# A change to a kernel

A Trainium2 kernel in raw Bass. Each change is traced through the code before it is run; then its result is given, and at the end why.

## The inputs

From the reference program:

~~~python
D_MODEL = 2048
BATCH = 1
SEQ = 256
DEPTH = 1
DEC_BATCH = 8
DEC_SEQ = 8
PAST_LEN = 256
PAGE_SIZE = 128
HEAD_DIM = 128
N_HEADS = D_MODEL // HEAD_DIM
N_ATT_HEADS = N_HEADS // 2
N_GDN_HEADS = N_HEADS - N_ATT_HEADS
W_ATT = N_ATT_HEADS * HEAD_DIM
W_GDN = N_GDN_HEADS * HEAD_DIM
D_IN = 3 * W_ATT + 4 * W_GDN + 2 * N_GDN_HEADS
MOBA_BLOCK = 256
MOBA_TOP_K = 3
Q_CHUNK = 16
GDN_CONV = 4
GDN_CHUNK = 64
D_FF = 256 * ((8 * D_MODEL // 3 + 255) // 256)
FFN_CONV = 3
NUM_BUCKETS = 32
MAX_DISTANCE = 128
EPS = 1e-6
NEG = -1e30
kernel_name = 'hymba_gdn_moba_convffn_step'
_drawn_inputs = setup_inputs
def setup_inputs(seed: int = 0) -> dict:
    key = jax.random.key(seed)
    ks = jax.random.split(key, 24)
    f32 = jnp.float32
    n_pages = PAST_LEN // PAGE_SIZE
    n_pool = (5 * DEC_BATCH * n_pages + 3) // 4
    def nrm(k, shape, s):
        return jax.random.normal(k, shape, f32) * s
    page_table = jax.random.permutation(ks[4], n_pool)[:DEC_BATCH * n_pages].reshape(DEC_BATCH, n_pages).astype(jnp.int32)
    dt = jnp.exp(jax.random.uniform(ks[12], (DEPTH, N_GDN_HEADS), f32, math.log(1e-3), math.log(1e-1)))
    return {
        'x_prompt': nrm(ks[0], (BATCH, SEQ, D_MODEL), 1.0),
        'x_sample': nrm(ks[1], (DEC_BATCH, DEC_SEQ, D_MODEL), 1.0),
        'cache_k': nrm(ks[2], (DEPTH, n_pool, PAGE_SIZE, N_ATT_HEADS, HEAD_DIM), 1.0),
        'cache_v': nrm(ks[3], (DEPTH, n_pool, PAGE_SIZE, N_ATT_HEADS, HEAD_DIM), 1.0),
        'page_table': page_table,
        'state_gdn': nrm(ks[5], (DEPTH, DEC_BATCH, N_GDN_HEADS, HEAD_DIM, HEAD_DIM), 0.1),
        'state_gdn_conv': nrm(ks[6], (DEPTH, DEC_BATCH, GDN_CONV - 1, 3 * W_GDN), 1.0),
        'state_ffn_conv': nrm(ks[7], (DEPTH, DEC_BATCH, FFN_CONV - 1, 2 * D_FF), 1.0),
        'rms_mix_w': 1.0 + nrm(ks[8], (DEPTH, D_MODEL), 0.02),
        'w_in': nrm(ks[9], (DEPTH, D_MODEL, D_IN), D_MODEL ** -0.5),
        'gdn_conv_w': nrm(ks[10], (DEPTH, GDN_CONV, 3 * W_GDN), GDN_CONV ** -0.5),
        'gdn_a_log': jnp.log(jax.random.uniform(ks[11], (DEPTH, N_GDN_HEADS), f32, 1.0, 16.0)),
        'gdn_dt_bias': dt + jnp.log(-jnp.expm1(-dt)),
        'gdn_norm_w': 1.0 + nrm(ks[13], (DEPTH, HEAD_DIM), 0.02),
        'w_out': nrm(ks[14], (DEPTH, D_MODEL, D_MODEL), D_MODEL ** -0.5),
        'rms_ffn_w': 1.0 + nrm(ks[15], (DEPTH, D_MODEL), 0.02),
        'w_up': nrm(ks[16], (DEPTH, D_MODEL, 2 * D_FF), D_MODEL ** -0.5),
        'ffn_conv_w': nrm(ks[17], (DEPTH, FFN_CONV, 2 * D_FF), FFN_CONV ** -0.5),
        'ffn_conv_b': nrm(ks[18], (DEPTH, 2 * D_FF), 0.02),
        'w_down': nrm(ks[19], (DEPTH, D_FF, D_MODEL), D_FF ** -0.5),
        'rel_bias': nrm(ks[20], (NUM_BUCKETS, N_ATT_HEADS), 0.5),
        'final_norm_w': 1.0 + nrm(ks[21], (D_MODEL,), 0.02),
    }
def setup_inputs(seed=0):
    import zlib
    import numpy as np
    out = dict(_drawn_inputs(seed))
    spreads = {}
    factors = {'gdn_norm_w': 6.364, 'rms_ffn_w': 2.745, 'ffn_conv_b': 4.121, 'final_norm_w': 2.765}
    for name, (base, spread) in spreads.items():
        noise = np.random.default_rng([zlib.crc32(name.encode()), seed]).standard_normal(out[name].shape)
        drawn = base * np.exp(spread * noise) if base else spread * noise
        out[name] = jnp.asarray(drawn.astype(out[name].dtype))
    for name, factor in factors.items():
        out[name] = (out[name] * factor).astype(out[name].dtype)
    return out
~~~

## The kernel

This version passes the check below. Parts that the changes do not touch are left out, as marked.

~~~python
import math
import numpy as np
import concourse.bass as bass
from concourse import mybir
F32 = mybir.dt.float32
F32R = mybir.dt.float32r
I32 = mybir.dt.int32
ACT = mybir.ActivationFunctionType
ALU = mybir.AluOpType
AX = mybir.AxisListType
P = 128
DM = 2048
KT = DM // P
SEQ, DB, DT = 256, 8, 8
NS = DB * DT
# ... lines 16 to 31 left out
def constants():
    i = np.arange(P)
    c, r = i[None, :], i[:, None]
    parts = {
# ... lines 36 to 44 left out
        "batch": (r // DT == np.arange(DB)[None, :]),
# ... lines 46 to 79 left out
    for name, pairs, per in PHASES:
# ... lines 81 to 115 left out
def scalar_steps():
    return [("P", "ab"), ("V", "ab"), ("P", "abt"), ("V", "sc1"), ("A", "sc2"), ("V", "sc3"), ("P", "cum"),
            ("V", "sc4"), ("A", "sc5")]
STATE_HEADS = (1, 2, 3, 0)
STATE_SLOTS = (1, 2, 0, 1)
def decay_steps(k):
    return [("V", "gt", *k), ("P", "cg", *k), ("V", "dm", *k), ("A", "de", *k), ("V", "dc", *k)]
def gdn_steps(g):
    decay = decay_steps((g, 0))
    s = decay[:1] + [("A", "qs", g, 0), ("P", "nr", g, 0), ("V", "ss", g, 0), ("G", "rn", g, 0)] + decay[1:]
    tail = []
    for u in (0, 1, 2):
        k, nxt = (g, u), (g, u + 1)
        if k == (1, 2):
            s += [("P", "gs"), ("A", "gs"), ("G", "gs"), ("G", "hk", 0)]
        s += [("P", "kk", *k)]
        if u < 2:
            s += [("A", "qs", *nxt)]
# ... lines 134 to 148 left out
        if u == 0:
            beside[4] = beside.pop(2) + beside[4]
        if u == 1:
            beside[2] += [("G", "zv", g)]
        states = [[], [("P", "sh", g, 0), ("G", "si", g, 3)], [("P", "sh", g, 1)],
                  [("P", "sh", g, 2)], [("P", "sh", g, 3)]] if u == 2 else []
        turn_at = 4 if u == 1 else 2
        for l in unit_levels(u):
            s += [("P", "pl", *k, l)] + (tail[1:2] if l == turn_at else []) + [("A", "pl", *k, l)] + (states.pop(0) if states else [])
            if u < 2 and l != unit_levels(u)[-1]:
                s += [("G", "mk", *k, 2 * l)]
            s += (tail[2:] if l == turn_at else []) + [("P", "dx", *k, l), ("V", "dx", *k, l)] + (states.pop(0) if states else [])
            s += beside.get(l, [])
        s += [x for part in states for x in part]
        if u < 2:
            s += [("G", "xd", *k), ("P", "ph", *k), ("A", "ph", *k), ("P", "dh", *k), ("V", "dh", *k),
                  ("P", "pf", *k), ("V", "dg", *k), ("A", "pf", *k), ("P", "df", *k), ("V", "df", *k)]
        if u == 1:
            s += [("P", "ks", *k), ("V", "ks", *k)]
        if u == 2:
            s += [("V", "ks", *k)]
        s += [("P", "u", *k), ("A", "u", *k), ("P", "os", *k), ("A", "o", *k)]
        if u < 2:
            s += [("V", "st", *k)]
            if u == 1:
                s += [("G", "so", g, 4)]
        if u:
            s += [("V", "oc", *k), ("A", "oq", *k)]
        if u == 2:
            s += [("V", "um", g, 0)]
        s += [("V", "o1", *k), ("G", "or", *k)]
        tail = [("V", "o2", *k), ("P", "ot", *k), ("V", "oz", *k)]
    for j in range(4):
        s += [("P", "us", g, j)] + ([("V", "um", g, j + 1)] if j < 3 else [])
        s += [("V", "us", g, j), ("G", "so", g, j)] + ([("G", "s2", g)] if j == 1 else [])
    return s + tail
# ... lines 185 to 195 stand in the diff
            s += [("P", "S", g, h + 1), ("V", "S", g, h + 1)]
        s += [("V", "N", g, h), ("P", "T", g, h), ("A", "T", g, h)] + ([("A", "E", g, h + 1)] if h < 3 else [])
        s += [("P", "O", g, h), ("A", "O", g, h)]
    s += [("P", "kt", g, 0), ("G", "qz", g), ("A", "kt", g, 0), ("V", "kt", g, 0), ("V", "qz", g, 0)]
    soft = []
    for q in range(2):
# ... lines 202 to 208 stand in the diff
            soft = soft[3:]
            if b == 3:
                s += [("V", "SS", g, 0), ("V", "qz", g, 1), ("A", "SE", g, 0), ("V", "SN", g, 0)]
                soft = [("P", "PT", g, 0), ("A", "PT", g, 0), None,
                        ("P", "PV", g, 0), ("A", "PV", g, 0), None,
                        ("P", "OT", g, 0), ("A", "OT", g, 0), None]
            s = [x for x in s if x]
            if ("P", "PV", g, 0) in s and ("G", "pv", g, 4) not in s:
                s += [("G", "pv", g, 4 + j) for j in range(4)]
    s += [("V", "SS", g, 1), ("A", "SE", g, 1), ("V", "SN", g, 1), ("P", "PT", g, 1), ("A", "PT", g, 1), ("P", "PV", g, 1),
          ("A", "PV", g, 1), ("P", "OT", g, 1), ("A", "OT", g, 1)]
    return s
def ffn_param_steps():
    s = []
    for r in range(5):
        s += [("P", "fp", r), ("A", "fp", r)]
    return s
LENGTH = {
# ... lines 227 to 233 stand in the diff
    "G": {"rn": 0, "or": 0, "so": 0, "si": 0, "s2": 0, "gs": 0, "zm": 0, "zv": 0, "kv": 0, "pk": 0, "pv": 0, "hk": 100, "mk": 9, "xd": 0, "qz": 0},
}
AHEAD = {"P": 0, "A": -1, "V": -1, "G": -4}
PACE = {"P": 0.85, "A": 1, "V": 1, "G": 1}
SPREAD = {"delta": 1.4, "attention": 1.25}
PARTS = 4
LO_LATER = 8
EARLY_A = ("hk", "hb", "pk", "pv", "kv")
def gdn_first(x, start):
    if x[2:4] in ((0, 0), (1, 0)):
        if x[1] in ("qs", "nr", "gt", "kk"):
            return start + 19
        if x[1] == "tv":
            return start + 27
    return start + 34 if x[1] == "oz" else 0
def schedule():
    slots = {(c, r): [] for c in range(-1, NC1) for r in range(PARTS)}
    slots[-1, 0] = setup_steps()
    slots[0, 2] += quarter_turns(2)
    slots[1, 1] += quarter_turns(3)
    for t in range(3):
        slots[1 + t, 0] += row_root_steps(t)
    slots[3, 1] += late_setup_steps()
    slots[4, 0] += [("A", "alog"), ("V", "wab"), ("V", "di")]
    slots[ROOT_AT, 1] += [("P", "root"), ("V", "root")]
    chain = [(x, ROOT_AT + 1) for x in scalar_steps()]
    chain += [(x, gdn_first(x, FIRST["g0"])) for x in gdn_steps(0)]
    chain += [(x, gdn_first(x, FIRST["g1"])) for x in gdn_steps(1)]
    def att_first(x, early, start, second):
        if x[1] in EARLY_A:
            return early
        return second if x[1] in ("PT", "PV", "OT") and x[3] == 1 else start
    chain += [(x, att_first(x, FIRST["a0"] + 18, FIRST["a1"] + 2, FIRST["a1"] + 19)) for x in att_steps(0)]
    chain += [(x, FIRST["wg"] + 1) for x in (("A", "ma", 0), ("V", "ma", 0))]
    chain += [(x, att_first(x, FIRST["a1"] + 20, FIRST["wg"] + 2, FIRST["wa0"] + 3)) for x in att_steps(1)]
    order = [x for x, _ in chain]
    attention = set(att_steps(0) + att_steps(1))
    def length(x):
        if x == ("G", "hk", 0):
# ... lines 273 to 276 left out
    for c in range(NC1):
        for r in range(PARTS):
            at += 40 / PARTS
            while i < len(chain):
                x, first = chain[i]
                if first > c or ready > at:
                    break
                slots[c, r].append(x)
                if x[0] == "P":
                    at += length(x)
                    ready = at + AHEAD["P"]
                else:
                    ready = max(ready, at) + length(x) + AHEAD[x[0]]
                i += 1
                while i < len(chain) and chain[i][0][0] != "P" and chain[i][1] <= c:
                    x = chain[i][0]
                    slots[c, r].append(x)
                    ready += length(x) + AHEAD[x[0]]
                    i += 1
            for until, last in ((FIRST["a0"] + 3, ("G", "so", 0, 3)), (FIRST["a1"] + 3, ("G", "so", 1, 3)),
                                (FIRST["wa1"] - 1, chain[-1][0])):
                end = order.index(last) + 1
                if (c, r) == (until, 0 if until < FIRST["wg"] else PARTS - 1) and i < end:
                    slots[c, r] += order[i:end]
                    i = end
                    ready = at
    for g in range(2):
        slots[FIRST["wg"] - 5 + 2 * g, PARTS - 1] += [("A", "mg", g), ("V", "mg", g)]
    slots[FIRST["wa0"] + 1, 0].append(("A", "fload"))
    slots[FIRST["wa1"] - 1, PARTS - 1] += [("A", "ma", 1), ("V", "ma", 1), ("G", "fz")]
    steps = ffn_param_steps()
    for n in range(5):
        slots[FIRST["wa1"] + 1 + n, 0] += steps[2 * n:2 * n + 2]
    return slots
SLOTS = schedule()
TRANSFERS = {"si", "s2", "so", "gs", "hk", "kv", "pk", "pv"}
def tallies():
# ... lines 314 to 320 stand in the diff
    return at
TALLY = tallies()
NGA = 28
NB = FT // 4
NLOOP = (NB - 1) // 2
NROWS = 3
def before_group(g):
    return ("V", "us", 0, 3) if g else ("A", "rb")
def wa_pair(c):
    return c - FIRST["wa1"] if FIRST["wa1"] <= c < NC1 else None
def block_start(blk):
    if isinstance(blk, int) and blk == 0:
        return NC1
    return blk * 24 + (NC1 + 16 - 24)
def down_start(blk):
    return blk * 24 + (NC1 + 16 + 16) if not (isinstance(blk, int) and blk == NB - 1) else NC1 + 16 + 24 * (NB - 1)
def heads(ap, n):
    return ap[:, 0:4 * n].rearrange("p (h n) -> p h n", h=4)
def build(nc, I, O):
    base = -(-nc.sbuf_base // 64) * 64
    top = nc.sbuf_usable_end
    class Span:
        def __init__(self, at):
            self.at = at
        def put(self, name, shape, dt=F32):
            size = 4 * int(np.prod(shape[1:]))
            t = nc.alloc_sbuf_tensor_at(name, shape, dt, offset=self.at)
            self.at += -(-size // 64) * 64
            assert self.at <= top, (name, self.at - top)
            return t
    sp_ = Span(base)
    raw = sp_.put("w_raw", [P, RING, CQ, CC])
    whi = sp_.put("w_hi", [P, RING, CQ, CC], F32R)
    wlo = sp_.put("w_lo", [P, RING, CQ, CC], F32R)
    xres = sp_.put("x_res", [P, KT, TOK])
    yo_at = sp_.at
    xhi = sp_.put("x_hi", [P, KT, TOK], F32R)
# ... lines 358 to 361 left out
    ptab = sp_.put("page_table_row", [1, 16], I32)
# ... lines 363 to 382 left out
    S = m.put("state", [P, 4, P])
# ... lines 384 to 388 left out
    ssm = m.put("state_s", [P, 2, DB, P])
# ... lines 390 to 392 left out
    prevT = m.put("prev_t", [P, DB * 3, 24])
    gnew = m.put("gdn_new", [P, 27, 24])
    ssm2 = nc.alloc_sbuf_tensor_at("state_s2", [P, DB, P], F32, offset=xx_at)
# ... lines 396 to 422 left out
    kp = a.put("k_pages", [P, 2, 2, 4, P])
    vp_at = a.at
    vp = a.put("v_pages", [P, 4, 2, 4, P])
    hk = nc.alloc_sbuf_tensor_at("hankel", [P, 4, 2 * P], F32, offset=vp_at + 3 * 4096)
# ... lines 427 to 446 left out
    n_pool = I["cache_k"].shape[1]
    rb_dram = nc.dram_tensor("rb_scratch", (NH, 3 * P), F32, kind="Internal").ap()
    psA = nc.alloc_psum_tensor("ps_proj", [P, 4, 512], F32)
# ... lines 450 to 456 left out
    for name, n in (("ssx", 3), ("rsx", 3), ("mh", 8), ("dtb", 8), ("alog", 8), ("ab", 48), ("sa", 24), ("sb", 24),
# ... lines 458 to 475 left out
    def f_sample(kind, j):
        return facc[:, kind, j, 258:338].rearrange("p (b s) -> p b s", b=DB)[:, :, 0:DT]
    def sample_of_acc(j):
        return acc[:, j, 259:347].rearrange("p (b s) -> p b s", b=DB)[:, :, 0:DT]
# ... lines 480 to 487 left out
    done = {"P": sem("pe_step"), "V": sem("dve_step"), "A": sem("act_step"), "G": sem("pool_step")}
    link_sem = {"V": sem("dve_link"), "A": sem("act_link"), "G": sem("pool_link")}
# ... lines 490 to 493 left out
    ab_in, pt_in = sem("ab_in"), sem("page_table_in")
    rb_out, hk_in, kv_out = sem("rb_out"), sem("hankel_in"), [sem(f"kv_out{i}") for i in range(2)]
    pk_in = [sem(f"k_pages_in{i}") for i in range(2)]
    s_in, s_out = ([sem(f"{k}{i}") for i in range(3)] for k in ("state_in", "state_out"))
    pv_in = [sem(f"v_pages_in{j}") for j in range(4)]
    st_out, gs_out, fl_in = sem("stateP_out"), sem("gnew_out"), sem("ffn_rows_in")
# ... lines 500 to 504 left out
    def link(e, E, ins):
        links[E] += 1
        ins.then_inc(link_sem[E], 1)
        e.wait_ge(link_sem[E], links[E])
    def after(e, *key):
        e.wait_ge(done[key[0]], TALLY[key])
# ... lines 511 to 528 left out
    def state(slot):
        return ssm2[:, :, :] if slot == 2 else ssm[:, slot]
# ... lines 531 to 536 left out
    w_in, w_out, w_up, w_down = (I[k][0] for k in ("w_in", "w_out", "w_up", "w_down"))
    def chunk_source(c):
        name, p, q, per = CHUNKS[c]
# ... lines 540 to 548 left out
    with block:
        @block.sync
        def _(sp):
            def load(slot, src, use):
                sp.dma_start(raw[:, slot], src).then_inc(raw_in[slot], 16)
            prompt = I["x_prompt"][0].rearrange("(t p) d -> p t d", p=P)
            sample = I["x_sample"].rearrange("b t d -> (b t) d")
            def x_quarter(q):
                cols_ = slice(512 * q, 512 * q + 512)
                sp.dma_start(xraw[:, 0:2, cols_], prompt[:, :, cols_]).then_inc(x_in[q], 16)
                if q == 0:
                    sp.dma_start(cst[:, 0:P], I["consts"][:, 0:P]).then_inc(ident_in, 16)
# ... lines 561 to 569 left out
            sp.dma_start(cst[:, P:], I["consts"][:, P:]).then_inc(consts_in, 16)
# ... lines 571 to 574 left out
            def up_source(i, q):
                pp_, kind, kq = q // 8, (q // 4) % 2, UP_ROWS[q % 4]
                rows = w_up[kq * CQ * P:(kq + 1) * CQ * P, :].rearrange("(k p) n -> p k n", p=P)
                return rows[:, :, bass.DynSlice(i * 512 + kind * DFF + pp_ * CC, CC)]
            def down_source(i, d):
                return w_down[bass.DynSlice(i * 512, 512), d * CC:(d + 1) * CC].rearrange("(k p) n -> p k n", p=P)
            def stream(c, src):
# ... lines 582 to 599 left out
            for ready, count, out, tile_ in (
# ... lines 601 to 607 left out
                sp.dma_start(out, tile_).then_inc(fin["out"], 16)
            sp.wait_ge(fin["out"], 16 * 6)
        @block.scalar
        def _(act):
            def finish(ins):
                ins.then_inc(done["A"], 1)
            def hi_part(c, slot, use):
                act.wait_ge(raw_in[slot], use * 16 + 16)
                if not isinstance(c, int) or c >= RING:
                    act.wait_ge(mm_done, c - RING + 1)
                act.activation(whi[:, slot], raw[:, slot], ACT.Copy).then_inc(hi_done, 1)
# ... lines 619 to 624 left out
            def silu(n):
# ... lines 626 to 634 left out
                for j in range(2):
                    ins = act.activation(reg[g][:, t + j, SEQ:TOK].rearrange("p (b t) -> p b t", b=DB),
                                         sample_of_acc(j), ACT.Silu)
                ins.then_inc(silu_done, 1)
            def step(x):
# ... lines 640 to 672 left out
                elif name == "sc2":
                    after(act, "V", "sc1")
                    link(act, "A", act.activation(sm("sb"), sm("sb"), ACT.Exp, scale=-1.0))
                    act.activation(sm("tmp").rearrange("p (u h) -> p u h", u=3),
                                   sm("ab").rearrange("p (u c) -> p u c", u=3)[:, :, 8:16], ACT.Exp, scale=-1.0)
                    finish(act.activation(sm("sb"), sm("sb"), ACT.Ln, bias=1.0))
                elif name == "sc5":
# ... lines 680 to 685 left out
                elif name == "qs":
# ... lines 687 to 700 left out
                elif name in ("pl", "ph"):
# ... lines 702 to 721 left out
                    finish(ins)
                elif name == "oq":
                    rows = out_rows(k[1])
                    after(act, "V", "oc", *k)
                    finish(act.activation(pp[rows].rearrange("p h d -> p (h d)"), bv[rows].rearrange("p h d -> p (h d)"), ACT.Square))
                elif name == "gs":
                    after(act, "P", "gs")
                    act.activation(gst[:, 0:4, :].rearrange("p r c -> p (r c)"), b0, ACT.Copy)
                    act.activation(gst[:, 4, :], b1[:, 0:P], ACT.Copy)
                    finish(act.activation(gst[0:8, 5, :], b1[0:8, P:2 * P], ACT.Copy))
                elif name == "kv":
                    g, t = k
                    n = unit(t)[0]
                    after(act, "P", "kv", g, t)
                    if g == 0 and t == 0:
                        after(act, "V", "us", 1, 3)
                        act.wait_ge(hk_in, 16)
                    if 3 * g + t >= 2:
                        act.wait_ge(kv_out[t % 2 if g == 0 else (t + 1) % 2], 32 * ((3 * g + t) // 2))
                    if g == 1:
                        act.wait_ge(kv_out[t % 2], 32 * (1 if t == 1 else 2))
                    k_bank, v_bank = (b0, b1) if t == 1 else (b2, b3)
                    act.activation(kst[0:n, (3 * g + t) % 2].rearrange("p h d -> p (h d)"), k_bank[0:n], ACT.Copy)
                    finish(act.activation(vt[0:n, t].rearrange("p h d -> p (h d)"), v_bank[0:n], ACT.Copy))
                elif name == "E":
                    g, h = k
                    after(act, "V", "S", g, h)
                    s_ = sc[:, h % 2]
                    r_ = ast[:, h % 2]
                    act.activation(s_[:, 0:256], s_[:, 0:256], ACT.Exp, bias=r_[:, 0:1], accum_out=r_[:, 2:3])
                    finish(act.activation(s_[:, 256:384], s_[:, 256:384], ACT.Exp, bias=r_[:, 1:2], accum_out=r_[:, 3:4]))
                elif name == "T":
                    g, h = k
                    after(act, "P", "T", g, h)
                    finish(act.activation(pt[:, h % 2], b2[:, 0:384], ACT.Copy))
                elif name == "O":
# ... lines 758 to 763 stand in the diff
                elif name == "SE":
                    q = k[1]
                    after(act, "V", "SS", *k)
                    finish(act.activation(sc[:, q, 0:TOK], sc[:, q, 0:TOK], ACT.Exp, bias=ast[:, q, 0:1], accum_out=ast[:, q, 2:3]))
                elif name == "PT":
                    after(act, "P", "PT", *k)
                    after(act, "G", "qz", k[0])
                    for i in range(2):
                        act.activation(diagonal(pz[:, i, :]), b3[:, i * P:i * P + P].rearrange("p (h j t) -> p j h t", h=4, j=4), ACT.Copy)
                    finish(act.activation(po[0:NS, :], b3[0:NS, 256:384], ACT.Copy))
                elif name == "PV":
                    after(act, "P", "PV", *k)
                    finish(act.activation(ob[:, :], b3[:, 384:512], ACT.Copy))
                elif name == "OT":
                    g, q = k
                    after(act, "P", "OT", *k)
                    finish(act.activation(reg[g][:, 0:4, SEQ + 32 * q:SEQ + 32 * q + 32],
                                          b3[:, 0:P].rearrange("p (h s) -> p h s", h=4), ACT.Copy))
                elif name == "mg":
                    g = k[0]
                    after(act, "V", "oz", g, 2)
                    after(act, "P", "SS", 0, DB - 1)
                    finish(act.activation(zhi[:, 4 * g:4 * g + 4, :], zz[:, 4 * g:4 * g + 4, :], ACT.Copy))
                elif name == "ma":
                    g = k[0]
                    act.wait_ge(mm_done, FIRST["wg"])
                    after(act, "A", "OT", g, 1)
                    finish(act.activation(xhi[:, 4 * g:4 * g + 4, :], reg[g][:, 0:4, :], ACT.Copy))
                elif name == "fload":
                    act.wait_ge(mm_done, FIRST["wa0"])
                    act.dma_start(frow[0:88, 0:3, :], I["ffn_conv_w"][0].rearrange("m (f c) -> f m c", c=P)).then_inc(fl_in, 16)
                    act.dma_start(frow[0:88, 3, :], I["ffn_conv_b"][0].rearrange("(f c) -> f c", c=P)).then_inc(fl_in, 16)
                    for b in range(DB):
                        act.dma_start(frow[0:88, 4 + 2 * b:6 + 2 * b, :],
                                      I["state_ffn_conv"][0, b].rearrange("r (f c) -> f r c", c=P)).then_inc(fl_in, 16)
                elif name == "fp":
                    r = k[0]
                    after(act, "P", "fp", r)
# ... lines 802 to 818 left out
            act.dma_start(prow[0:96, 0, :], I["gdn_conv_w"][0].rearrange("m (f c) -> (m f) c", c=P)).then_inc(prow_in, 16)
            act.dma_start(prow[96:112, 0, :], I["rms_mix_w"][0].rearrange("(f c) -> f c", c=P)).then_inc(prow_in, 16)
            act.dma_start(prow[112:128, 0, :], I["rms_ffn_w"][0].rearrange("(f c) -> f c", c=P)).then_inc(prow_in, 16)
            act.dma_start(prow[0:16, 1, :], I["final_norm_w"].rearrange("(f c) -> f c", c=P)).then_inc(prow_in, 16)
            act.dma_start(prow[16:17, 1, :], I["gdn_norm_w"]).then_inc(prow_in, 16)
            prev_rows = I["state_gdn_conv"][0].rearrange("b r (f c) -> (b r f) c", c=P)
# ... lines 825 to 929 left out
        def _(dve):
# ... lines 931 to 936 left out
            def lo_part(c, slot):
                dve.wait_ge(hi_done, c + 1)
                dve.tensor_tensor(wlo[:, slot], raw[:, slot], whi[:, slot].bitcast(F32), ALU.subtract).then_inc(lo_done, 1)
            def evac(n):
# ... lines 941 to 950 left out
                if name[0] == "a":
                    if p == 0:
                        after(dve, "V", "us", g, 3)
                        after(dve, "V", "oz", g, 2)
                        after(dve, "P", "us", g, 3)
# ... lines 956 to 958 left out
                else:
# ... lines 960 to 964 left out
                    for j in range(2):
                        ins = tt(ue[:, j, 3 + SEQ:347].rearrange("p (b s) -> p b s", b=DB)[:, :, 3:11],
                                 two[:, j, SEQ:TOK].rearrange("p (b t) -> p b t", b=DB),
                                 root1[:, SEQ:TOK].rearrange("p (b t) -> p b t", b=DB), ALU.mult)
# ... lines 969 to 1008 left out
            def step(x):
# ... lines 1010 to 1032 left out
                elif name == "ab":
                    after(dve, "P", "ab")
# ... lines 1035 to 1055 left out
                elif name == "sc1":
                    after(dve, "P", "abt")
                    after(dve, "A", "alog")
                    dve.tensor_copy(sm("ab", P, 0, 32), b1[:, 0:32])
                    chain(dve.tensor_copy(sm("ab", NS, 32, 48), b1[0:NS, 32:48]))
                    chain(tt(sm("sa").rearrange("p (u h) -> p u h", u=3),
                             sm("ab").rearrange("p (u c) -> p u c", u=3)[:, :, 0:8], over_heads(sm("dtb"), 3), ALU.add))
                    finish(dve.scalar_tensor_tensor(out=sm("sb"), in0=sm("sa"), scalar=-1.0, in1=sm("sa"),
                                                    op0=ALU.mult, op1=ALU.max))
                elif name == "sc3":
                    after(dve, "A", "sc2")
# ... lines 1067 to 1073 left out
                    finish(tt(sm("gm", NS).rearrange("p (h b) -> p h b", h=8), over_free(sm("g", NS, 16, 24), DB),
# ... lines 1075 to 1146 left out
                elif name == "dx":
# ... lines 1148 to 1150 left out
                    if k[1] < 2 and k[2] == LEVELS[-1]:
                        if k[0:2] == (1, 0):
                            dve.wait_ge(s_out[2], 16)
# ... lines 1154 to 1188 left out
                elif name == "st":
                    g, u = k
                    after(dve, "P", "os", g, u)
                    if u == 0:
                        if g == 1:
                            dve.wait_ge(st_out, 16)
# ... lines 1195 to 1199 left out
                elif name == "o1":
                    u = k[1]
                    rows = out_rows(u)
                    after(dve, "A", "oq" if u else "o", *k)
# ... lines 1204 to 1219 left out
                elif name == "um":
# ... lines 1221 to 1223 left out
                    else:
                        after(dve, "P", "us", g, h - 1)
                    finish(tt(umask[0:NS, :, :], over_heads(ub[0:NS, STATE_HEADS[h], :], 4), over_free(C("batch4", NS), P), ALU.mult))
                elif name == "us":
                    g, h = k
                    after(dve, "P", "us", g, h)
                    dve.wait_ge(s_in[STATE_SLOTS[h]], 16 * (2 * g + 1, g + 1, 2 * g + 2, 2 * g + 2)[h])
                    a0 = (4 * g + STATE_HEADS[h]) * DB
                    st_ = state(STATE_SLOTS[h])
                    chain(tt(st_, st_, over_free(sm("eglS", P, a0, a0 + DB), P), ALU.mult))
                    bank = h % 2 * 2
                    finish(tt(st_, psB[:, bank:bank + 2, :].rearrange("p k (b e) -> p (k b) e", b=4), st_, ALU.add))
                elif name == "hk":
                    g = k[0]
                    after(dve, "P", "hk", g)
                    dve.wait_ge(s_out[2], 32)
# ... lines 1240 to 1252 left out
                elif name == "S":
# ... lines 1254 to 1257 left out
                    if h == 0:
                        after(dve, "V", "hk", g)
# ... lines 1260 to 1265 left out
                elif name == "N":
                    g, h = k
                    s_ = sc[:, h % 2]
                    after(dve, "A", "E", g, h)
# ... lines 1270 to 1273 left out
                elif name == "kt":
                    after(dve, "P", "kt", *k)
# ... lines 1276 to 1293 left out
                elif name == "SN":
                    q = k[1]
                    after(dve, "A", "SE", *k)
# ... lines 1297 to 1347 left out
            def f_evac(blk, r):
# ... lines 1349 to 1354 left out
                for j in range(2):
                    ins = tt(fue[:, kind, j, 2 + SEQ:338].rearrange("p (b s) -> p b s", b=DB)[:, :, 2:10],
                             two[:, j, SEQ:TOK].rearrange("p (b t) -> p b t", b=DB),
                             rs2[:, SEQ:TOK].rearrange("p (b t) -> p b t", b=DB), ALU.mult)
                ins.then_inc(f["evac"], 1)
            def f_conv(blk, r, part):
# ... lines 1361 to 1363 left out
                if part != 1:
# ... lines 1365 to 1367 left out
                    dve.tensor_scalar(fnewT[:, ft:ft + 2, 2:18].rearrange("p f (b r) -> p f b r", b=DB),
                                      fue[:, kind, :, 2 + SEQ:338].rearrange("p j (b s) -> p j b s", b=DB)[:, :, :, 8:10],
# ... lines 1370 to 1384 left out
            def f_hidden(blk, r):
# ... lines 1386 to 1391 left out
                for j in range(2):
                    ins = tt(hf[:, r // 2, j, SEQ:TOK].rearrange("p (b t) -> p b t", b=DB), f_sample(0, j), f_sample(1, j), ALU.mult)
# ... lines 1394 to 1403 left out
            def f_events(blk, q, par):
                if q == 0:
                    after(dve, "A", "fp", 4)
# ... lines 1407 to 1476 left out
            def scale(rows, t, at_, src=None):
                out = yo[rows, t, at_]
                return dve.tensor_scalar(out, out if src is None else src, small[rows, cols["rsx"][0] + t:cols["rsx"][0] + t + 1], None, ALU.mult)
# ... lines 1480 to 1489 left out
        def _(pe):
            def finish(ins):
                ins.then_inc(done["P"], 1)
            def products(c, slot, out_bank, k0, first, last, rhs_hi, rhs_lo, between=lambda r: None, first_tile=None):
                pe.wait_ge(lo_done, c + 1)
                for j in range(2):
                    o = out_bank[:, j, 0:TOK]
                    for kk_ in range(CQ):
                        hi = whi[:, slot, kk_, j * P:(j + 1) * P]
                        lo = wlo[:, slot, kk_, j * P:(j + 1) * P]
# ... lines 1500 to 1545 left out
            def step(x):
# ... lines 1547 to 1577 left out
                elif name == "ab":
# ... lines 1579 to 1585 left out
                elif name == "abt":
                    after(pe, "V", "ab")
# ... lines 1588 to 1603 left out
                elif name == "nr":
                    g, u = k
                    n = unit(u)[0]
                    after(pe, "A", "qs", g, u)
# ... lines 1608 to 1638 left out
                elif name == "kk":
# ... lines 1640 to 1643 left out
                    if (g, u) == (1, 2):
                        after(pe, "A", "gs")
# ... lines 1646 to 1650 left out
                elif name == "pl":
# ... lines 1652 to 1665 left out
                elif name == "dx":
                    n = unit(k[1])[0]
                    after(pe, "A", "pl", *k)
# ... lines 1669 to 1744 left out
                elif name == "ot":
# ... lines 1746 to 1748 left out
                    after(pe, *(("V", "ss", k[0], 2) if k[1] == 0 else ("V", "st", k[0], 1) if k[1] == 1 else ("V", "us", k[0], 3)))
# ... lines 1750 to 1752 left out
                elif name == "sh":
                    g, h = k
                    slot = (0, 1, 2, 0)[h]
                    pe.wait_ge(s_in[slot], 16 * (2 * g + 1, 2 * g + 1, g + 1, 2 * g + 2)[h])
# ... lines 1757 to 1759 left out
                    for r in range(4):
                        for part, kind in ((0, 8), (NS, 0)):
                            for j in range(2):
                                b = 4 * j + r
                                ins = pe.matmul(b3[part + 32 * j:part + 32 * j + 32, h * P:(h + 1) * P],
                                                reg[g][:, kind + h, 32 * b:32 * b + 32], state(slot)[:, b, :],
                                                start=h == 0 and r == 0, stop=h == 3 and r == 3, skip_group_check=True)
                    finish(ins)
                elif name == "us":
                    g, h = k
                    after(pe, "V", "um", g, h)
                    after(pe, *(("V", "us", g, h - 2) if h > 1 else ("V", "oc", g, 2) if h else ("A", "o", g, 2)))
# ... lines 1772 to 1775 left out
                elif name == "gs":
# ... lines 1777 to 1783 left out
                elif name == "hk":
# ... lines 1785 to 1787 left out
                    for i in range(2):
                        ins = pe.matmul(psB[:, 2 + i, :], C("flip"), hk[:, 2 * i:2 * i + 2, :].rearrange("p h x -> p (h x)"),
                                        start=True, stop=True)
                    finish(ins)
                elif name == "kv":
# ... lines 1793 to 1795 left out
                    after(pe, *(("A", "kv", g, 0) if t == 2 else ("V", "hb", g)))
# ... lines 1797 to 1800 left out
                elif name == "S":
                    g, h = k
                    if h == 0:
                        pe.wait_ge(evac_done, 16 + 6 * g + 6)
                        after(pe, "A", "kv", g, 1)
# ... lines 1806 to 1810 left out
                elif name == "T":
                    g, h = k
                    after(pe, "V", "N", g, h)
                    if h == 0:
                        after(pe, "A", "kv", g, 2)
# ... lines 1816 to 1826 left out
                elif name == "hb":
                    g = k[0]
                    after(pe, "V", "hk", g)
# ... lines 1830 to 1832 left out
                elif name == "kt":
                    g, b = k
                    pe.wait_ge(pk_in[b % 2], 32 * (DB // 2 * g + b // 2 + 1))
                    if b == 0:
                        after(pe, "A", "O", g, 3)
                    else:
                        after(pe, "A", "kt", g, b - 1)
                        after(pe, "V", "kt", g, b - 1)
                    for i, bank in ((0, b0), (1, b1)):
                        for h in range(4):
                            ins = turn(bank[:, h * P:(h + 1) * P], kp[:, b % 2, i, h, :], P)
                    finish(ins)
                elif name == "SS":
                    g, b = k
                    q, j = b // 4, b % 4
                    after(pe, "A", "kt", g, b)
                    after(pe, "V", "kt", g, b)
# ... lines 1850 to 1860 left out
                elif name == "PT":
# ... lines 1862 to 1867 left out
                elif name == "PV":
                    g, q = k
                    after(pe, "A", "PT", g, q)
                    for j in range(4):
                        pe.wait_ge(pv_in[j], 32 * (2 * g + q + 1))
                        for i in range(2):
                            for h in range(4):
                                at = P * j + 32 * h
                                pe.matmul(b3[32 * h:32 * h + 32, 384:512], pz[:, i, at:at + 32], vp[:, j, i, h, :],
# ... lines 1877 to 1881 left out
                elif name == "OT":
                    after(pe, "A", "PV", *k)
                    finish(turn(b3[:, 0:P], ob[:, :], P))
                elif name == "fp":
                    r = k[0]
                    pe.wait_ge(fl_in, 16 * (2 + DB))
                    if r >= 2:
                        after(pe, "A", "fp", r - 2)
# ... lines 1890 to 1955 left out
            def turn_y(q):
                pe.wait_ge(fin["w"], 2 * q + 2)
                pe.wait_ge(*((fin["ev"], 3 * q) if q else (fin["ne"], 5)))
                for t in range(3):
                    n, c0 = unit(t)
                    for j in range(4):
                        out, tile_ = psA[y_rows(t, q), t, j * P:(j + 1) * P], xn[:, q % 2, j, c0:c0 + n]
                        if y_rows(t, q).start:
                            ins = pe.matmul(out, tile_, C("ident"), start=True, stop=True)
                        else:
                            ins = turn(out, tile_, P)
# ... lines 1967 to 1982 left out
        def _(pool):
            def finish(ins):
                ins.then_inc(done["G"], 1)
            def pads(n):
# ... lines 1987 to 1995 left out
                for j in range(2):
                    ins = pool.tensor_copy(ue[:, j, 3 + SEQ:347].rearrange("p (b s) -> p b s", b=DB)[:, :, 0:3],
                                           prevT[:, :, ft + j].rearrange("p (b r) -> p b r", b=DB))
                ins.then_inc(pads_done, 1)
            def new_rows(n):
# ... lines 2001 to 2005 left out
                for j in range(2):
                    pool.tensor_copy(gnew[:, 0:3, ft + j], ue[:, j, SEQ:SEQ + 3])
                    ins = pool.tensor_copy(gnew[:, 3:27, ft + j].rearrange("p (b r) -> p b r", b=DB),
                                           ue[:, j, 3 + SEQ:347].rearrange("p (b s) -> p b s", b=DB)[:, :, 8:11])
# ... lines 2010 to 2013 left out
            def step(x):
# ... lines 2015 to 2034 left out
                elif name == "xd":
                    after(pool, "V", "dx", *k, LEVELS[-1])
                    if k == (1, 0):
                        pool.wait_ge(s_out[2], 16)
# ... lines 2039 to 2055 left out
                elif name in ("si", "s2"):
                    g, h = k if name == "si" else (k[0], 0)
                    slot = (0, 1, 2, 0)[h] if name == "si" else 1
                    if name == "s2":
                        pool.wait_ge(s_out[1], 16 * (2 * g + 1))
# ... lines 2061 to 2065 left out
                    elif g:
                        pool.wait_ge(s_out[h], 16 * (1, 2)[h])
                    else:
                        after(pool, "A", "rb")
                    if h == 2 and g:
                        pool.wait_ge(s_out[2], 16)
                    pool.dma_start(state(slot), I["state_gdn"][0, :, 4 * g + h].rearrange("b d e -> d b e"))\
                        .then_inc(s_in[slot], 16)
                elif name == "so":
                    g, h = k
                    if h == 4:
                        after(pool, "V", "st", g, 1)
                        pool.dma_start(O["sp"][0, 0, 4 * g:4 * g + 4].rearrange("h d e -> d h e"), S[:, :, :]).then_inc(st_out, 16)
                    else:
                        after(pool, "V", "us", g, h)
                        slot = STATE_SLOTS[h]
                        pool.dma_start(O["ss"][0, :, 4 * g + STATE_HEADS[h]].rearrange("b d e -> d b e"), state(slot))\
                            .then_inc(s_out[slot], 16)
                elif name == "gs":
                    after(pool, "A", "gs")
                    rows_p = 72
                    gp_ = O["gcp"][0, 0].rearrange("r (f c) -> (r f) c", c=P)
                    gs_ = O["gcs"][0].rearrange("b r (f c) -> (b r f) c", c=P)
                    pool.dma_start(gp_, gst[0:rows_p, 0, :]).then_inc(gs_out, 16)
                    pool.dma_start(gs_[0:P - rows_p, :], gst[rows_p:P, 0, :]).then_inc(gs_out, 16)
                    for r in range(1, 6):
                        n = min(P, 648 - r * P)
                        pool.dma_start(gs_[r * P - rows_p:r * P - rows_p + n, :], gst[0:n, r, :]).then_inc(gs_out, 16)
                elif name == "hk":
                    g = k[0]
                    if g == 0:
                        pool.wait_ge(rb_out, 16)
                        after(pool, "A", "gs")
                    else:
                        after(pool, "P", "PV", 0, 1)
                    src = bass.AP(rb_dram.tensor, 4 * g * 3 * P, [[1, P], [3 * P, 4], [1, 2 * P]])
                    pool.dma_start(hk[:, :, :], src).then_inc(hk_in, 16)
                elif name == "kv":
                    g, t = k
                    n, c0 = unit(t)
                    after(pool, "A", "kv", g, t)
                    hs = slice(4 * g, 4 * g + 4)
                    for key, tile_ in (("k", kst[0:n, (3 * g + t) % 2]), ("v", vt[0:n, t])):
                        if t < 2:
                            out = O[key + "p"][0, 0, c0:c0 + n, hs]
# ... lines 2111 to 2146 stand in the diff
                    for i in range(2):
                        pool.wait_ge(kv_out[i], 32 * ((2, 1), (3, 3))[g][i])
                    pool.memset(qz[:, :], 0.0)
                    finish(pool.memset(pz[:, :, :], 0.0))
                elif name == "fz":
                    after(pool, "V", "ma", 1)
                    for i in range(2):
                        pool.wait_ge(kv_out[i], 32 * 3)
                    finish(pool.memset(fue[:, :, :, 0:2], 0.0))
                else:
                    raise KeyError(x)
            def square_sum(p, squared, summed):
                pool.wait_ge(squared, p + 1)
                two = sqb[:, p % 2]
                if p == 0:
                    pool.tensor_tensor(rs2[:, :], two[:, 0, :], two[:, 1, :], ALU.add).then_inc(summed, 1)
                else:
                    link(pool, "G", pool.tensor_tensor(two[:, 0, :], two[:, 0, :], two[:, 1, :], ALU.add))
                    pool.wait_ge(summed, p)
                    pool.tensor_tensor(rs2[:, :], rs2[:, :], two[:, 0, :], ALU.add).then_inc(summed, 1)
            after(pool, "V", "init")
            pool.wait_ge(x_in[1], 32)
            pool.dma_start(sm("dtb"), I["gdn_dt_bias"].broadcast_to([P, NH])).then_inc(rows_in, 16)
            pool.dma_start(sm("alog"), I["gdn_a_log"].broadcast_to([P, NH])).then_inc(rows_in, 16)
            pool.dma_start(sm("rb", NBK), I["rel_bias"]).then_inc(rows_in, 16)
            pool.dma_start(wab[:, :, :], w_in[:, 7 * W:].rearrange("(k p) n -> p k n", p=P)).then_inc(ab_in, 16)
            pool.dma_start(ptab[:, :], I["page_table"].rearrange("b n -> (b n)").rearrange("(a n) -> a n", a=1)).then_inc(pt_in, 16)
            for x in SLOTS[-1, 0]:
                if x[0] == "G":
                    step(x)
            for c in range(NC1):
                if c == 4:
                    after(pool, "G", "rbout")
                    pool.memset(ue[:, :, 0:3], 0.0).then_inc(pads_done, 1)
                    pads(0)
                for n, (name, p) in enumerate(PAIRS[:NGA]):
# ... lines 2183 to 2194 left out
            def f_pads(blk, r, par):
                n = blk * 4 + r
                kind = r % 2
                if n == 0:
                    after(pool, "A", "fp", 4)
                if not isinstance(n, int) or n >= 2:
                    pool.wait_ge(f["conv"], n - 1)
                for j in range(2):
                    old = pF[:, blk * 4 + kind * FT + r // 2 * 2 + j, 4:20].rearrange("p (b r) -> p b r", b=DB)
                    ins = pool.tensor_tensor(fue[:, kind, j, 2 + SEQ:338].rearrange("p (b s) -> p b s", b=DB)[:, :, 0:2],
                                             old, C("ones", P, 16).rearrange("p (b r) -> p b r", b=DB), ALU.mult)
# ... lines 2206 to 2220 left out
            for b in range(DB):
# ... lines 2222 to 2227 left out
            pool.wait_ge(st_out, 32)
            for i in range(3):
                pool.wait_ge(s_out[i], 16 * (2, 4, 2)[i])
            for i in range(2):
                        pool.wait_ge(kv_out[i], 32 * 3)
_INS = ["x_prompt", "x_sample", "cache_k", "cache_v", "page_table", "state_gdn", "state_gdn_conv", "state_ffn_conv",
        "rms_mix_w", "w_in", "gdn_conv_w", "gdn_a_log", "gdn_dt_bias", "gdn_norm_w", "w_out", "rms_ffn_w", "w_up",
        "ffn_conv_w", "ffn_conv_b", "w_down", "rel_bias", "final_norm_w"]
_OUTS = [("yp", (1, SEQ, DM)), ("ys", (DB, DT, DM)), ("kp", (1, 1, SEQ, NH, P)), ("vp", (1, 1, SEQ, NH, P)),
         ("sp", (1, 1, NH, P, P)), ("gcp", (1, 1, 3, 3 * W)), ("fcp", (1, 1, 2, 2 * DFF)),
         ("ks", (1, DB, DT, NH, P)), ("vs", (1, DB, DT, NH, P)), ("ss", (1, DB, NH, P, P)),
         ("gcs", (1, DB, 3, 3 * W)), ("fcs", (1, DB, 2, 2 * DFF))]
def kernel(**inputs):
# ... lines 2241 to 2245 left out
    I = {n[3:-5]: nc.dram_tensor(n, a.shape, mybir.dt.from_np(a.dtype), kind="ExternalInput").ap() for n, a in arrays.items()}
    O = {n: nc.dram_tensor(f"out_{n}_dram", s, F32, kind="ExternalOutput").ap() for n, s in _OUTS}
    build(nc, I, O)
    r = run_bass_kernel_spmd(nc, [arrays], core_ids=[0])
    return tuple(r.results[0][f"out_{n}_dram"] for n, _ in _OUTS)
~~~

## The check

Each version is built for the chip and then run in the instruction-level simulator with its race detector on. The run must end, and the outputs must be finite and agree with the reference within bounds. A version can fail by a data race, a semaphore race, a deadlock, NaN or inf, wrong values, a read of memory that it has not written, or a refusal by the build. The simulator fills memory that was never written with NaN and refuses most reads of bytes that still belong to an earlier tile.

## Change 1, to the kernel above

~~~diff
--- before.py
+++ after.py
@@ -185,11 +185,11 @@
 def unit_levels(u):
     return LEVELS[1:] if u < 2 else LEVELS[1:3]
 def att_steps(g):
-    s = ([("G", "hk", g)] if g else []) + [("G", "pk", g, 0), ("G", "pk", g, 1)]
+    s = [("G", "hk", g)] if g else []
     s += [("P", "hk", g), ("V", "hk", g), ("P", "hb", g), ("V", "hb", g)]
     for t in range(3):
         s += [("P", "kv", g, t), ("A", "kv", g, t), ("G", "kv", g, t)]
-    s += [("G", "pv", g, 2), ("G", "pv", g, 0), ("G", "pv", g, 1), ("G", "pv", g, 3)]
+    s += [("A", "pk", g, 0), ("A", "pk", g, 1), ("G", "pv", g, 2), ("G", "pv", g, 0), ("G", "pv", g, 1), ("G", "pv", g, 3)]
     s += [("P", "S", g, 0), ("V", "S", g, 0), ("A", "E", g, 0)]
     for h in range(4):
         if h < 3:
@@ -202,7 +202,7 @@
         for b in range(4 * q, 4 * q + 4):
             s += [("P", "SS", g, b)]
             if b < DB - 2:
-                s += [("G", "pk", g, b + 2)]
+                s += [("A", "pk", g, b + 2)]
             s += soft[:1]
             if b < DB - 1:
                 s += [("P", "kt", g, b + 1)] + soft[1:3] + [("A", "kt", g, b + 1), ("V", "kt", g, b + 1)]
@@ -227,7 +227,7 @@
     "P": {"nr": 5, "cg": 9, "kk": 12, "tk": 6, "tv": 6, "pl": 6, "dx": 6, "ph": 4, "dh": 6, "pf": 5, "df": 5, "u": 9,
           "os": 20, "ot": 6, "gs": 7,
           "ks": 9, "us": 12, "sh": 11, "hk": 20, "kv": 12, "S": 11, "O": 12, "kt": 10, "hb": 6, "SS": 6, "PT": 4, "PV": 16, "OT": 2, "ab": 76},
-    "A": {"sc2": 25, "sc5": 24, "ab": 10, "qs": 10, "pl": 8, "o": 10, "oq": 0, "kv": 16, "E": 14, "SE": 9, "gs": 10, "kt": 8, "PT": 9, "fp": 22},
+    "A": {"sc2": 25, "sc5": 24, "ab": 10, "qs": 10, "pl": 8, "o": 10, "oq": 0, "kv": 16, "E": 14, "SE": 9, "gs": 10, "pk": 0, "kt": 8, "PT": 9, "fp": 22},
     "V": {"sc1": 11, "sc3": 50, "sc4": 15, "ss": 0, "gt": 0, "dm": 10, "dc": 0, "kk": 20, "kq": 9, "tk": 0, "bv": 0,
           "o2": 0, "oz": 0, "dx": 10, "dh": 4, "df": 4, "dg": 6, "ks": 8, "st": 0, "oc": 10, "o1": 0, "um": 8, "us": 28, "hk": 40,
           "S": 16, "N": 9, "SS": 15, "SN": 7, "kt": 8, "hb": 12, "qz": 3},
@@ -314,7 +314,7 @@
     n, at = {}, {}
     for at_ in sorted(SLOTS):
         for x in SLOTS[at_]:
-            if (x[0] == "G" and x[1] in TRANSFERS) or x[1] == "fload":
+            if (x[0] == "G" and x[1] in TRANSFERS) or x[1] in ("fload", "pk"):
                 continue
             n[x[0]] = n.get(x[0], 0) + 1
             at[x] = n[x[0]]
@@ -758,6 +758,21 @@
                     g, h = k
                     after(act, "P", "O", g, h)
                     finish(act.activation(reg[g][:, h, 0:SEQ], b3[:, 0:SEQ], ACT.Copy))
+                elif name == "pk":
+                    g, b = k
+                    if (g, b) == (0, 0):
+                        act.wait_ge(pt_in, 16)
+                        after(act, "V", "us", 1, 3)
+                        act.wait_ge(st_out, 32)
+                        for i in range(3):
+                            act.wait_ge(s_out[i], 16 * (2, 4, 2)[i])
+                    elif b > 1 or g:
+                        after(act, "P", "kt", *((g, b - 2) if b > 1 else (0, DB - 2 + b)))
+                    for i in range(2):
+                        page = act.value_load(ptab[0:1, 2 * b + i:2 * b + i + 1], min_val=0, max_val=n_pool - 1)
+                        src = I["cache_k"][0].rearrange("n s h d -> n s (h d)")[bass.DynSlice(page, 1), :, 512 * g:512 * g + 512]
+                        act.dma_start(kp[:, b % 2, i].rearrange("p h d -> p (h d)"), src.rearrange("a s c -> (a s) c"))\
+                            .then_inc(pk_in[b % 2], 16)
                 elif name == "kt":
                     after(act, "P", "kt", *k)
                     finish(act.activation(ktp[:, :, 0:P], heads(b0, P), ACT.Copy))
@@ -2111,36 +2126,24 @@
                         else:
                             out = O[key + "s"][0, :, :, hs].rearrange("b t h d -> (b t) h d")
                         pool.dma_start(out, tile_).then_inc(kv_out[(3 * g + t) % 2], 16)
-                elif name in ("pk", "pv"):
+                elif name == "pv":
                     g, b = k
-                    if (g, name, b) == (0, "pk", 0):
-                        pool.wait_ge(pt_in, 16)
                     page = [pool.value_load(ptab[0:1, 2 * b + i:2 * b + i + 1], min_val=0, max_val=n_pool - 1) for i in range(2)]
-                    if name == "pk":
-                        slot = b % 2
-                        if b > 1 or g:
-                            after(pool, "P", "kt", *((g, b - 2) if b > 1 else (0, DB - 2 + b)))
-                        cache, tile_, arrived = I["cache_k"], kp, pk_in
-                    else:
-                        slot = b % 4
-                        if b > 3 or g:
-                            after(pool, "P", "PV", *((g, 0) if b > 3 else (0, 1)))
-                        if b == 3:
-                            after(pool, "P", "hk", g)
-                        cache, tile_, arrived = I["cache_v"], vp, pv_in
-                    if (g, name, b) == (0, "pk", 0):
-                        after(pool, "V", "um", 1, 3)
-                        pool.wait_ge(st_out, 32)
-                    elif (g, name, b) == (0, "pv", 2):
+                    slot = b % 4
+                    if b > 3 or g:
+                        after(pool, "P", "PV", *((g, 0) if b > 3 else (0, 1)))
+                    if b == 3:
+                        after(pool, "P", "hk", g)
+                    if (g, b) == (0, 2):
                         pool.wait_ge(gs_out, 16 * 7)
-                    elif (g, name, b) == (0, "pv", 0):
+                    elif (g, b) == (0, 0):
                         after(pool, "V", "us", 1, 3)
                         for i in range(3):
                             pool.wait_ge(s_out[i], 16 * (2, 4, 2)[i])
                     for i in range(2):
-                        src = cache[0].rearrange("n s h d -> n s (h d)")[bass.DynSlice(page[i], 1), :, 512 * g:512 * g + 512]
-                        pool.dma_start(tile_[:, slot, i].rearrange("p h d -> p (h d)"), src.rearrange("a s c -> (a s) c"))\
-                            .then_inc(arrived[slot], 16)
+                        src = I["cache_v"][0].rearrange("n s h d -> n s (h d)")[bass.DynSlice(page[i], 1), :, 512 * g:512 * g + 512]
+                        pool.dma_start(vp[:, slot, i].rearrange("p h d -> p (h d)"), src.rearrange("a s c -> (a s) c"))\
+                            .then_inc(pv_in[slot], 16)
                 elif name == "qz":
                     g = k[0]
                     after(pool, "A", "O", g, 3)
~~~

### Trace

1. The diff, in order.
   - `att_steps`, top: `("G","pk",g,0/1)` leave the head of the list. `("A","pk",g,0/1)` now follow the three `kv` steps, just before the G `pv` steps.
   - `att_steps`, loop: the `b+2` load moves from G to A.
   - `LENGTH["A"]` gains `"pk": 0`.
   - `tallies` skips any `pk`.
   - Act `step` gains `pk`: waits on `pt_in`, V `us`, `st_out`, `s_out`, P `kt`; register loads from `ptab`; DMAs into `kp`, incrementing `pk_in`.
   - Pool `pk/pv` shrinks to `pv`: reads `ptab`, writes `vp`, increments `pv_in`. The `pt_in`, V `um` and `st_out` waits are gone from it.

2. Tallies: does the new A step shift counts? The Act `pk` branch ends in `.then_inc(pk_in[b % 2], 16)` with no `finish`, and `x[1] in ("fload", "pk")` is skipped, so `done["A"]` and TALLY agree. The keys `("A","pk",g,b)` are waited on by nobody through `after`. `LENGTH["A"]["pk"]` exists for the scheduler. `EARLY_A` goes by `x[1]`, so placement works; the chain keeps its order on each engine.

3. Counts of `pk_in`. For g=0: b=0 gives slot 0 value 32, b=1 gives slot 1 value 32, b=2 gives slot 0 value 64, and b=7 gives slot 1 value 128. P `kt` waits `32 * (DB // 2 * g + b // 2 + 1)`: b=0 gives 32, b=2 gives 64, b=7 gives 128; g=1, b=0 gives 160. These agree. The two DMAs of one step share a semaphore, but the wait needs both full sixteens. The next use of the slot is issued only after `kt(b-2)`, which had already passed its own wait. No semaphore race here.

4. WAR on `kp`. Loading b=2 waits P `kt(0,0)`, the reader of slot 0. Loading (1,0) waits `kt(0,6)` and (1,1) waits `kt(0,7)`, matching `(0, DB - 2 + b)`. Loading (0,1) has no wait of its own, yet it follows (0,0) on the Act stream, whose waits have passed. Closed.

5. Could Act block for ever? Act `pk(0,0)` waits `s_out` at 32, 64, 32. `STATE_SLOTS = (1, 2, 0, 1)` gives per g one store from slot 0, two from slot 1 and one from slot 2; over two g that is 32, 64, 32. Those stores are G `so(g,h)`, earlier in the chain, each waiting V `us(g,h)`, also earlier. `st_out` reaches 32 from the two `so(g,4)`. `pk(0,2)` comes after P `SS(0,0)` in the chain and needs only `kt(0,0)`, which depends on A `O(0,3)`, earlier on Act. `pk(1,0)` needs `kt(0,6)`, from the earlier list. No cycle.

6. Does the move lose an order with Pool work on bytes under `kp`? `kp` overlays older buffers (the waits on `st_out` suggest it). Formerly Pool's own order helped. Now Act `pk(0,0)` follows A `kv(0,0)`, which waits P `kv`, which waits V `hb(0)`. On the Vector stream V `hb(0)` comes after V `o2(1,2)` and V `oz(1,2)` of the preceding chain. By its name and chain position V `o2` consumes G `or(1,2)`, though its wait lines are left out. State stores are covered by the explicit `st_out` and `s_out` waits, and V `us(1,3)` is later than the old V `um(1,3)`. Nothing printed shows a hole on the `kp` side.

7. New operands: DMAs issued from ACT are HWDGE per the Trainium skill's DMA page; this is a plain fp32 copy from HBM to SBUF, with no cast or accumulate, so it is legal. Act DMAs already appear in `fload`. A value load on Act is the same kind of call as on Pool.

8. Now the waits that left Pool. Old text: `if (g, name, b) == (0, "pk", 0): pool.wait_ge(pt_in, 16)`, and that was the first `ptab` reader on Pool, so every later Pool `value_load` was behind it. New Pool text begins:
   `page = [pool.value_load(ptab[0:1, 2 * b + i:2 * b + i + 1], ...`
   with no `pt_in` wait. The first one is `pv(0,2)`, reading entries 4 and 5. The writer is `pool.dma_start(ptab[:, :], ...).then_inc(pt_in, 16)`. Does issue by the same Pool queue order it? The skill's DMA page says the ordering available is the completion semaphore; issuing the DMA earlier is not completion.

9. Is there a path through Act, which does wait `pt_in`? That wait is in A `pk(0,0)`, after A `kv(0,2)` on Act. Pool before `pv(0,2)` runs G `kv(0,2)`, whose last Act wait is `after(pool, "A", "kv", 0, 2)`: one Act step too early. `pk` increments no `done["A"]`, and Pool never waits `pk_in`. The next waits in `pv(0,2)` are `gs_out` and in `pv(0,0)` `us` and `s_out`; none follows `pt_in`, and the loads precede them anyway. Pool learns of later Act steps only at `qz`, after `O(0,3)`, by which time `pv` 2, 0, 1, 3 have all read.

10. Could another Pool step wait `pt_in`? Some Pool lines are left out (2015 to 2034, 2039 to 2055, 2183 to 2194), but the passing code placed the wait exactly at its first printed `ptab` reader, and no printed line elsewhere waits on it. In time the transfer is long finished by then, so the page numbers would be right; the order, however, has no edge, which is what a race detector reports.

11. The `st_out` wait also left Pool. `pv(0,2)` waits only `gs_out`, and `pv(0,0)` waits `us` and `s_out`. If `vp` overlays `S`, its loads have no wait on the store's own `st_out`. The layout lines are left out; the waits suggest `S` lies under `kp`. This stays open and secondary.

12. Weighing: counts, slots and progress hold. The certain gap is the Pool register read of `ptab` without any order after its load DMA, met first at `pv(0,2)`. Values should be right, so the forecast is a data race report, with the residual chance resting on an unseen `pt_in` wait on Pool or a detector that does not follow register loads.

Verdict before the run: it fails with a data race (chance of passing: 20 in 100).

### Result

The version passed the check. It also gave the right result on a Trainium2 chip.

## Why change 1 passed

A near version failed with a data race:

~~~text
RaceCondition: Single-core race (core 0)
WRITE(k_pages_105) without proper synchronization with prior op READ(state_s_80) that updates state_out0 to 32, but this WRITE only waited on state_out0 >= 16. Both are SDMA packets (numbered per (queue, engine) ring, over the whole run, in the order their producers registered them): prior is packets on SWDGE queue 0 (qPoolDynamic) engines 0,1,2,3,4,5,6,7,8,9,10,11,12,13,14,15 (#32 on engine 0); current is packets on HWDGE queue of Activation (qActDynamicHW) engines 0,1,2,3,4,5,6,7,8,9,10,11,12,13,14,15 (#10 on engine 0): different DMA queues, and nothing but a waited semaphore orders packets  [cut]
[cut]
~~~

From that version to this one:

~~~diff
--- before.py
+++ after.py
@@ -186,9 +186,9 @@
     return LEVELS[1:] if u < 2 else LEVELS[1:3]
 def att_steps(g):
-    s = ([("G", "hk", g)] if g else []) + [("A", "pk", g, 0), ("A", "pk", g, 1)]
+    s = [("G", "hk", g)] if g else []
     s += [("P", "hk", g), ("V", "hk", g), ("P", "hb", g), ("V", "hb", g)]
     for t in range(3):
         s += [("P", "kv", g, t), ("A", "kv", g, t), ("G", "kv", g, t)]
-    s += [("G", "pv", g, 2), ("G", "pv", g, 0), ("G", "pv", g, 1), ("G", "pv", g, 3)]
+    s += [("A", "pk", g, 0), ("A", "pk", g, 1), ("G", "pv", g, 2), ("G", "pv", g, 0), ("G", "pv", g, 1), ("G", "pv", g, 3)]
     s += [("P", "S", g, 0), ("V", "S", g, 0), ("A", "E", g, 0)]
     for h in range(4):
@@ -763,6 +763,8 @@
                     if (g, b) == (0, 0):
                         act.wait_ge(pt_in, 16)
-                        after(act, "V", "um", 1, 3)
+                        after(act, "V", "us", 1, 3)
                         act.wait_ge(st_out, 32)
+                        for i in range(3):
+                            act.wait_ge(s_out[i], 16 * (2, 4, 2)[i])
                     elif b > 1 or g:
                         after(act, "P", "kt", *((g, b - 2) if b > 1 else (0, DB - 2 + b)))
~~~

`kp` appears to share bytes with the recurrent-state buffers. The near version's message reports a write of `k_pages` against a store still reading `state_s`. When the load ran on Pool, it shared the `qPoolDynamic` queue with those stores and came after G `so(1,3)`, which waits V `us(1,3)`. On Activation neither protection remains. The message says the queues differ and that only a waited semaphore orders the packets.

The near version waited for V `um(1,3)`, which the chain places before V `us(1,2)`. The store G `so(1,2)` uses slot 0 (`STATE_SLOTS = (1, 2, 0, 1)`) and raises `state_out0` from 16 to 32, but Act was known to be past 16 only. This version waits `act.wait_ge(s_out[i], 16 * (2, 4, 2)[i])`, that is 32, 64 and 32, the full store counts over both groups. `st_out` at 32 covers both stores of `S`. Moving the loads behind A `kv` also puts them after that step's own V `us(1,3)` wait.

The page table holds on Pool too. By the skill's DMA page every SWDGE transfer posts from all 16 engines, and each post follows that engine's earlier writes. G `s2` waits for a later Pool store, `pool.wait_ge(s_out[1], 16 * (2 * g + 1))`, so `ptab` has landed before `pv(0,2)`. Whether the checker uses this edge is not shown.

The trace in hindsight. Steps 9, 10 and 12 went wrong. Step 8's "issuing the DMA earlier is not completion" is true, but it does not settle the question. Step 9 searched only through Act, and step 10's "the order, however, has no edge" was assumed. Pool's earlier step `s2(0)` waits `s_out[1]` at 16. At that point only `so(0,0)` can have supplied the count, because `so(0,3)` comes later on Pool. `so(0,0)` is a Pool DMA issued long after the `ptab` load, and the skill page's strongly ordered increments carry the completion over. `xd(1,0)` waits `s_out[2]` in the same way. Step 12's "certain gap" and its forecast of a race rest on the same assumption.

Step 5 recounted 32, 64, 32 correctly but used them only to rule out a deadlock. Step 6 mentioned them in passing, though they cover the stores that the near version's message names. Step 6 also leaned on the name of V `o2` for a wait that is not printed.

Step 11's doubt about `st_out` produced no failure in this passing version. Whether `vp` meets `S` is not printed.

To carry over. When a load moves from the Pool DMA queue to Activation's, list every store that still reads the overlaid bytes and wait for each one's full semaphore count. Before calling a removed DMA wait a race, look for a later full-count wait on the same SWDGE queue, whose ordered increments cover the earlier write.
